# Gated delta-net decay: cumulative gate sums re-referenced to the tile midpoint, with an extra matrix for the gate-sum matmuls

A Trainium2 kernel in raw Bass, reviewed for correctness before it was run.

## The reference

~~~python
import jax, jax.numpy as jnp
from jax import lax
import numpy as np
D_MODEL = 1024
BATCH = 1
SEQ = 1024
DEPTH = 1
ATTN_HEAD_DIM = 64
ATTN_HEADS_PER_GROUP = 4
ATTN_GROUPS = ((128, 1), (512, 4), (2048, 16))
N_ATTN_GROUPS = 3
ATTN_HEADS = ATTN_HEADS_PER_GROUP * N_ATTN_GROUPS
ATTN_WIDTH = ATTN_HEADS * ATTN_HEAD_DIM
ATTN_OUT_WIDTH = ATTN_HEADS_PER_GROUP * ATTN_HEAD_DIM
ATTN_BLOCK = 128
DN_HEADS = 4
DN_HEAD_DIM = 128
DN_WIDTH = DN_HEADS * DN_HEAD_DIM
DN_CONV = 4
DN_CHUNK = 64
D_FF = 2816
FFN_CONV = 3
NORM_EPS = 1e-6
IN_SIZES = (ATTN_WIDTH, ATTN_WIDTH, ATTN_WIDTH,
            3 * DN_WIDTH,
            DN_HEADS, DN_HEADS,
            DN_WIDTH,
            D_MODEL, D_MODEL)
IN_WIDTH = sum(IN_SIZES)
kernel_name = "hybrid_dilated_attn_gated_deltanet_convglu"
def rms_norm(x, w):
    x32 = x.astype(jnp.float32)
    y = x32 * lax.rsqrt(jnp.mean(x32 * x32, axis=-1, keepdims=True) + NORM_EPS)
    return (y * w.astype(jnp.float32)).astype(x.dtype)
def l2_norm(x):
    return x * lax.rsqrt(jnp.sum(x * x, axis=-1, keepdims=True) + NORM_EPS)
def causal_dwconv(x, w):
    K = w.shape[0]
    S = x.shape[1]
    xp = jnp.pad(x, ((0, 0), (K - 1, 0), (0, 0)))
    return sum(xp[:, j:j + S] * w[j] for j in range(K))
def dilated_window_attention(q, k, v, window, dilation):
    B, S, H, Dh = q.shape
    span = window // dilation
    L = S // dilation
    nb = -(-L // ATTN_BLOCK)
    Lp = nb * ATTN_BLOCK
    Bp = B * dilation
    def to_blocks(t):
        t = t.astype(jnp.float32).reshape(B, L, dilation, H, Dh).transpose(0, 2, 1, 3, 4)
        t = t.reshape(Bp, L, H, Dh)
        t = jnp.pad(t, ((0, 0), (0, Lp - L), (0, 0), (0, 0)))
        return t.reshape(Bp, nb, ATTN_BLOCK, H, Dh)
    qb, kb, vb = to_blocks(q), to_blocks(k), to_blocks(v)
    def band_keys(t):
        prev = jnp.pad(t[:, :-1], ((0, 0), (1, 0), (0, 0), (0, 0), (0, 0)))
        return jnp.concatenate([prev, t], axis=2)
    kw, vw = band_keys(kb), band_keys(vb)
    s = jnp.einsum('bnqhd,bnkhd->bnhqk', qb, kw) * (Dh ** -0.5)
    blk = jnp.arange(nb)[:, None] * ATTN_BLOCK
    qpos = blk + jnp.arange(ATTN_BLOCK)[None, :]
    kpos = blk - ATTN_BLOCK + jnp.arange(2 * ATTN_BLOCK)[None, :]
    rel = qpos[:, :, None] - kpos[:, None, :]
    valid = (rel >= 0) & (rel <= span) & (kpos[:, None, :] >= 0)
    s = jnp.where(valid[None, :, None], s, -jnp.inf)
    m = jnp.max(s, axis=-1, keepdims=True)
    p = jnp.exp(s - m)
    den = jnp.sum(p, axis=-1)
    o = jnp.einsum('bnhqk,bnkhd->bnqhd', p, vw) / jnp.swapaxes(den, 2, 3)[..., None]
    lse = jnp.swapaxes(m[..., 0] + jnp.log(den), 2, 3)
    o = o.reshape(Bp, Lp, H, Dh)[:, :L].reshape(B, dilation, L, H, Dh)
    o = o.transpose(0, 2, 1, 3, 4).reshape(B, S, H, Dh)
    lse = lse.reshape(Bp, Lp, H)[:, :L].reshape(B, dilation, L, H)
    lse = lse.transpose(0, 2, 1, 3).reshape(B, S, H)
    return o, lse
def gated_delta_rule_chunked(q, k, v, g, beta):
    B, S, H, dk = q.shape
    dv = v.shape[-1]
    C = DN_CHUNK
    N = S // C
    def chunk(t):
        return t.reshape(B, N, C, H, -1).transpose(0, 3, 1, 2, 4)
    qc, kc, vc = chunk(q), chunk(k), chunk(v)
    gc = jnp.cumsum(g.reshape(B, N, C, H).transpose(0, 3, 1, 2), axis=-1)
    bc = beta.reshape(B, N, C, H).transpose(0, 3, 1, 2)[..., None]
    kb, vb = kc * bc, vc * bc
    incl = jnp.tril(jnp.ones((C, C), dtype=bool))
    strict = jnp.tril(jnp.ones((C, C), dtype=bool), -1)
    decay = jnp.exp(jnp.where(incl, gc[..., :, None] - gc[..., None, :], -jnp.inf))
    M = jnp.where(strict, jnp.einsum('bhncd,bhnjd->bhncj', kb, kc) * decay, 0.0)
    A = jnp.eye(C, dtype=jnp.float32) + M
    rhs = jnp.concatenate([vb, kb * jnp.exp(gc)[..., None]], axis=-1)
    uw = lax.linalg.triangular_solve(A, rhs, left_side=True, lower=True, unit_diagonal=True)
    u, w = uw[..., :dv], uw[..., dv:]
    qk = jnp.einsum('bhncd,bhnjd->bhncj', qc, kc) * decay
    q_dec = qc * jnp.exp(gc)[..., None]
    k_dec = kc * jnp.exp(gc[..., -1:] - gc)[..., None]
    g_last = jnp.exp(gc[..., -1])
    def step(state, inp):
        u_i, w_i, qk_i, qd_i, kd_i, gl_i = inp
        v_new = u_i - jnp.einsum('bhcd,bhde->bhce', w_i, state)
        o_i = (jnp.einsum('bhcd,bhde->bhce', qd_i, state)
               + jnp.einsum('bhcj,bhje->bhce', qk_i, v_new))
        state = state * gl_i[..., None, None] + jnp.einsum('bhcd,bhce->bhde', kd_i, v_new)
        return state, o_i
    xs = tuple(jnp.moveaxis(t, 2, 0) for t in (u, w, qk, q_dec, k_dec, g_last))
    state0 = jnp.zeros((B, H, dk, dv), dtype=jnp.float32)
    _, o = lax.scan(step, state0, xs)
    return o.transpose(1, 0, 3, 2, 4).reshape(B, S, H, dv)
def hybrid_mixer(xn, w_in, dn_conv_w, dn_a_log, dn_dt_bias, dn_onorm_w, w_pa, w_pb, w_o):
    B, S, _ = xn.shape
    proj = xn @ w_in
    split_at = [int(i) for i in np.cumsum(IN_SIZES)[:-1]]
    aq, ak, av, dqkv, dbeta, da, dz, gate_a, gate_b = jnp.split(proj, split_at, axis=-1)
    hs = (B, S, N_ATTN_GROUPS, ATTN_HEADS_PER_GROUP, ATTN_HEAD_DIM)
    aq, ak, av = aq.reshape(hs), ak.reshape(hs), av.reshape(hs)
    outs, lses = [], []
    for gi, (window, dilation) in enumerate(ATTN_GROUPS):
        o_g, lse_g = dilated_window_attention(aq[:, :, gi], ak[:, :, gi], av[:, :, gi], window, dilation)
        outs.append(o_g)
        lses.append(lse_g)
    alpha = jax.nn.softmax(jnp.stack(lses, axis=0), axis=0)
    o_a = jnp.sum(alpha[..., None] * jnp.stack(outs, axis=0), axis=0)
    o_a = o_a.reshape(B, S, ATTN_OUT_WIDTH).astype(xn.dtype)
    dqkv = jax.nn.silu(causal_dwconv(dqkv, dn_conv_w)).astype(jnp.float32)
    dq, dk, dv = jnp.split(dqkv, 3, axis=-1)
    hd = (B, S, DN_HEADS, DN_HEAD_DIM)
    dq = l2_norm(dq.reshape(hd)) * (DN_HEAD_DIM ** -0.5)
    dk = l2_norm(dk.reshape(hd))
    dv = dv.reshape(hd)
    beta = jax.nn.sigmoid(dbeta.astype(jnp.float32))
    g = -jnp.exp(dn_a_log.astype(jnp.float32)) * jax.nn.softplus(
        da.astype(jnp.float32) + dn_dt_bias.astype(jnp.float32))
    o_b = gated_delta_rule_chunked(dq, dk, dv, g, beta)
    o_b = rms_norm(o_b, dn_onorm_w) * jax.nn.silu(dz.astype(jnp.float32).reshape(hd))
    o_b = o_b.reshape(B, S, DN_WIDTH).astype(xn.dtype)
    y = jax.nn.sigmoid(gate_a) * (o_a @ w_pa) + jax.nn.sigmoid(gate_b) * (o_b @ w_pb)
    return y @ w_o
def conv_glu_ffn(xn, w_up, conv_w, conv_b, w_down):
    h = causal_dwconv(xn @ w_up, conv_w) + conv_b
    gate, val = jnp.split(h, 2, axis=-1)
    return (jax.nn.silu(gate) * val) @ w_down
def setup_inputs(seed: int = 0) -> dict:
    key = jax.random.key(seed)
    ks = jax.random.split(key, 20)
    f32 = jnp.float32
    def nrm(k, shape, scale):
        return jax.random.normal(k, shape, f32) * scale
    dt = jnp.exp(jax.random.uniform(ks[5], (DEPTH, DN_HEADS), f32)
                 * (jnp.log(0.1) - jnp.log(0.001)) + jnp.log(0.001))
    return {
        "x": nrm(ks[0], (BATCH, SEQ, D_MODEL), 1.0),
        "norm1_w": 1.0 + nrm(ks[1], (DEPTH, D_MODEL), 0.02),
        "w_in": nrm(ks[2], (DEPTH, D_MODEL, IN_WIDTH), D_MODEL ** -0.5),
        "dn_conv_w": nrm(ks[3], (DEPTH, DN_CONV, 3 * DN_WIDTH), DN_CONV ** -0.5),
        "dn_a_log": jnp.log(jax.random.uniform(ks[4], (DEPTH, DN_HEADS), f32, 1.0, 16.0)),
        "dn_dt_bias": dt + jnp.log(-jnp.expm1(-dt)),
        "dn_onorm_w": 1.0 + nrm(ks[6], (DEPTH, DN_HEAD_DIM), 0.02),
        "w_pa": nrm(ks[7], (DEPTH, ATTN_OUT_WIDTH, D_MODEL), ATTN_OUT_WIDTH ** -0.5),
        "w_pb": nrm(ks[8], (DEPTH, DN_WIDTH, D_MODEL), DN_WIDTH ** -0.5),
        "w_o": nrm(ks[9], (DEPTH, D_MODEL, D_MODEL), D_MODEL ** -0.5),
        "norm2_w": 1.0 + nrm(ks[10], (DEPTH, D_MODEL), 0.02),
        "w_up": nrm(ks[11], (DEPTH, D_MODEL, 2 * D_FF), D_MODEL ** -0.5),
        "ffn_conv_w": nrm(ks[12], (DEPTH, FFN_CONV, 2 * D_FF), FFN_CONV ** -0.5),
        "ffn_conv_b": nrm(ks[13], (DEPTH, 2 * D_FF), 0.01),
        "w_down": nrm(ks[14], (DEPTH, D_FF, D_MODEL), D_FF ** -0.5),
        "final_norm_w": 1.0 + nrm(ks[15], (D_MODEL,), 0.02),
    }
def reference(x, norm1_w, w_in, dn_conv_w, dn_a_log, dn_dt_bias, dn_onorm_w, w_pa, w_pb, w_o,
              norm2_w, w_up, ffn_conv_w, ffn_conv_b, w_down, final_norm_w):
    for l in range(DEPTH):
        h = x + hybrid_mixer(rms_norm(x, norm1_w[l]), w_in[l], dn_conv_w[l], dn_a_log[l],
                             dn_dt_bias[l], dn_onorm_w[l], w_pa[l], w_pb[l], w_o[l])
        x = h + conv_glu_ffn(rms_norm(h, norm2_w[l]), w_up[l], ffn_conv_w[l], ffn_conv_b[l], w_down[l])
    return rms_norm(x, final_norm_w)
_drawn_inputs = setup_inputs
def setup_inputs(seed=0):
    import zlib
    import numpy as np
    out = dict(_drawn_inputs(seed))
    spreads = {}
    factors = {'norm1_w': 4.433,
     'dn_onorm_w': 7.956,
     'norm2_w': 13.966,
     'ffn_conv_b': 27.247,
     'final_norm_w': 8.183}
    for name, (base, spread) in spreads.items():
        noise = np.random.default_rng([zlib.crc32(name.encode()), seed]).standard_normal(out[name].shape)
        drawn = base * np.exp(spread * noise) if base else spread * noise
        out[name] = __import__('jax').numpy.asarray(drawn.astype(out[name].dtype))
    for name, factor in factors.items():
        out[name] = (out[name] * factor).astype(out[name].dtype)
    return out
~~~

## The kernel before

This version passed the check below.

Parts that the change does not touch are left out, as marked.

~~~python
from contextlib import ExitStack
import concourse.bass as bass
from concourse import mybir
F32 = mybir.dt.float32
F32R = mybir.dt.float32r
ALU = mybir.AluOpType
ACT = mybir.ActivationFunctionType
AX = mybir.AxisListType.X
P = 128
S = 1024
D = 1024
NT = S // P
KT = D // P
HALF = 512
EPS = 1e-6
DH = 64
AH = 4
GROUPS = ((128, 1), (512, 4), (2048, 16))
NG = len(GROUPS)
AW = NG * AH * DH
AO = AH * DH
OC = DH + 2
ATT_SCALE = DH ** -0.5
NEG = -1.0e30
NH = 4
DK = 128
DW = NH * DK
CONV = 4
BASE = 16
NBLK = P // BASE
LEVELS = (4, 5, 6)
NBR = (AO + DW) // P
FF = 2816
FT = FF // P
FCONV = 3
COL_Q, COL_K, COL_V = 0, AW, 2 * AW
COL_DN = 3 * AW
COL_BA = COL_DN + 3 * DW
COL_Z = COL_BA + 2 * NH
COL_GATE = COL_Z + DW
OL_AT, OH_AT, PRAW_AT, LAST_ROW_AT = 158880, 183456, 208288, 224672
PT_FFN = 0
PT_BIAS = FCONV * 2 * FT
PT_DN = PT_BIAS + 2 * FT
PT_N2 = PT_DN + CONV * 3 * NH
PT_COLS = PT_N2 + KT
# ... lines 47 to 71 left out
OFF_PE = ("nv", "load", "ml", "sv0", "sv1", "sv2", "ts", "tl", "ex")
def att_units():
    return [(g, i) for g in range(NG) for i in range(NT)]
FIRST_DIRECT = NT - 1
def mixer_schedule(jobs):
# ... lines 77 to 82 left out
    GAP = {"a_qk": 3, "a_pT": 2, "a_pv": 1}
# ... lines 84 to 146 left out
def build(nc, x, norm1_w, w_in, dn_conv_w, dn_a_log, dn_dt_bias, dn_onorm_w, w_pa, w_pb, w_o,
# ... lines 148 to 151 left out
    conv_d = nc.dram_tensor("conv_d", [4 * NH, P, S], F32, kind="Internal").ap()
    og_d = nc.dram_tensor("og_d", [NG, S, AH * OC], F32, kind="Internal").ap()
    ob_d = nc.dram_tensor("ob_d", [NH, P, S], F32, kind="Internal").ap()
    gate_d = nc.dram_tensor("gate_d", [2 * KT, P, S], F32, kind="Internal").ap()
    h_d = nc.dram_tensor("h_d", [S, D], F32, kind="Internal").ap()
    glu_d = nc.dram_tensor("glu_d", [FT, P, S], F32, kind="Internal").ap()
    gsum_d = nc.dram_tensor("gsum_d", [FT, P, HALF], F32, kind="Internal").ap()
    rows_d = nc.dram_tensor("rows_d", [2, NT, NH * P], F32, kind="Internal").ap()
    m_d = nc.dram_tensor("m_d", [NT, NBLK, NH, BASE, BASE], F32, kind="Internal").ap()
    t_d = nc.dram_tensor("t_d", [NT, NBLK, NH, 2, BASE, BASE], F32, kind="Internal").ap()
    with ExitStack() as top:
        top.enter_context(nc.allow_non_contiguous_dma(reason="a few small parameter rows"))
        def sem(name):
            return top.enter_context(nc.semaphore(name))
        def psum(name, cols=HALF):
            return top.enter_context(nc.psum_tensor(name, [P, cols], F32))
        def sb(ctx, name, shape, dt=F32):
            return ctx.enter_context(nc.sbuf_tensor(name, shape, dt))
# ... lines 170 to 197 left out
class UpRoom:
    def __init__(self, nc, sem, xh, xh_at, xl, xl_at, ring, s_raw, base):
        KB = 1024
        half = KT // 2
        def at(name, shape, offset, dt=F32):
            return nc.alloc_sbuf_tensor_at(name, shape, dt, offset=offset)
        self.t_at = base
# ... lines 205 to 276 left out
    def high(self, nc, act, t, q):
# ... lines 278 to 280 left out
        else:
            self.wait_raw(act, t)
        nc.scalar.activation(self.vh[q], self.source(t, q), ACT.Copy).then_inc(self.s_vhi, 1)
    def low(self, nc, pool, t, q):
        pool.wait_ge(self.s_vhi, 7 * (t - 1) + q + 1)
# ... lines 286 to 289 left out
def load_branch_columns(eng, raw, m, w_pa2, w_pb2, loaded):
    cols = slice(m * P, (m + 1) * P)
    load_columns(eng, raw[:, 0:AO // P, :], w_pa2[:, cols], loaded)
    load_columns(eng, raw[:, AO // P:NBR, :], w_pb2[:, cols], loaded)
def norm_head(nc, sem, xd, norm1_w, norm2_w, dn_conv_w, ffn_conv_w, ffn_conv_b, ident, ones, prm, small,
              xs, xn, junk, n1w, stage, tps, prm_ps, acc, xh, xl, w_in2, ring, m_ring, s_x):
    ss, ms, rstd, mhalf = small[:, 0:8], small[:, 8:16], small[:, 16:24], small[:, 24:32]
# ... lines 297 to 329 left out
    def scalar(act):
# ... lines 331 to 336 left out
        def high(i):
            act.wait_ge(s_tr, i + 1)
            nc.scalar.activation(xh[:, :, i * P:(i + 1) * P], tps[i % 2].rearrange("p (k c) -> p k c", k=KT),
                                 ACT.Copy).then_inc(s_hi, 1)
        square(0)
        square(1)
        square(2)
        for i in range(NT):
            high(i)
            if i == 0:
                act.wait_ge(m_raw[0], 16)
                nc.scalar.activation(wh[:, 0, :, 0:2 * NH], raw[:, 0, :, 0:2 * NH], ACT.Copy).then_inc(m_whi, 1)
            if i + 3 < NT:
                square(i + 3)
            if i == 2:
                act.wait_ge(m_raw[1], 16)
                nc.scalar.activation(wh[:, 1], raw[:, 1], ACT.Copy).then_inc(m_whi, 1)
    def constants(pool):
        nc.gpsimd.memset(mhalf, -0.5).then_inc(s_id, 1)
        nc.gpsimd.memset(ones[:], 1.0).then_inc(s_id, 1)
        nc.gpsimd.memset(ident[:], 0.0).then_inc(s_id, 1)
        pool.wait_ge(s_id, 3)
# ... lines 359 to 448 left out
HALVES = ((0, HALF), (HALF, S))
def mixer(nc, sem, sb, acc, bank_ab, att_ps, ident, ones, prm, small, xh, xl, xd,
# ... lines 451 to 455 left out
    NJ = len(jobs)
# ... lines 457 to 505 left out
    with ExitStack() as ctx:
        rows_at = [nc.sbuf_base + j * D * 4 for j in range(3)]
        U = sb(ctx, "U", [P, P])
        Ls = sb(ctx, "Ls", [P, P])
        lmask = sb(ctx, "lmask", [P, len(LEVELS), P])
        bmask = sb(ctx, "bmask", [P, NBLK])
# ... lines 512 to 515 left out
        dtb = sb(ctx, "dtb", [P, NH])
        g_all = sb(ctx, "g_all", [P, NT, NH])
        beta = sb(ctx, "beta", [P, NT, NH])
        dec = sb(ctx, "dec", [P, 3, NT, NH])
# ... lines 520 to 532 left out
        O = sb(ctx, "O", [P, AH, OC])
        assert nc.sbuf_base >= rows_at[-1] + D * 4
        mx = sb(ctx, "mx", [P, 2, AH])
        cbs2 = [sb(ctx, f"cbs{j}", [P, 4, NG, AH]) for j in range(2)]
        cbm2 = [sb(ctx, f"cbm{j}", [P, 4, AH]) for j in range(2)]
        rows_at.append(nc.sbuf_base)
        ckqk1 = sb(ctx, "ckqk1", [P, 2 * NH, P])
        rows_at.append(nc.sbuf_base)
        ckv, ckz = sb(ctx, "ckv", [P, NH, P]), sb(ctx, "ckz", [P, NH, P])
        rows_at.append(nc.sbuf_base)
        oo = sb(ctx, "d_o_on", [P, 2, NH, P])
        o1, on = oo[:, 0], oo[:, 1]
        rows_at.append(nc.sbuf_base)
        PT = sb(ctx, "PT", [P, AH * 2, P])
        gates_at = nc.sbuf_base
        XB, vb, KQd, DTr, Pb, X1, Ub, St = (
            sb(ctx, "d_" + name, [P, NH, P]) for name in
            ("kb_kbT", "vb_R", "KQd", "DTr", "P", "T_vn", "U", "S"))
        y_at = nc.sbuf_base
        kd1, WT1 = sb(ctx, "d_kd1", [P, NH, P]), sb(ctx, "d_WT1", [P, NH, P])
        assert y_at == gates_at + 4 * S * 4 and nc.sbuf_base == y_at + S * 4
        ol_at = nc.sbuf_base
        WT0, kd0 = sb(ctx, "d_WT0", [P, NH, P]), sb(ctx, "d_kd0", [P, NH, P])
        ckqk = [sb(ctx, "ckqk0", [P, 2 * NH, P]), ckqk1]
        kd, WT = [kd0, kd1], [WT0, WT1]
        assert nc.sbuf_base == ol_at + 2 * S * 4
        V = [sb(ctx, f"V{j}", [P, NT, AH, DH + 1]) for j in range(2)]
        vt = sb(ctx, "vt", [P, S])
        sc = sb(ctx, "sc", [P, AH, 2 * P])
        with ExitStack() as early:
            cs = sb(early, "cs", [P, 2, S])
            so = sb(early, "so", [P, 2, S])
            sqb = sb(early, "sqb", [P, S])
            bas = sb(early, "bas", [P, S])
            bat = sb(early, "bat", [P, 6, NT, 2 * NH])
            fold = sb(early, "fold", [P, 2 * NH])
            rows_t = [sb(early, f"rows_t{j}", [P, P]) for j in range(2)]
        oh_at = ol_at + NBR * S * 4
        qk = [sb(ctx, "qk0", [P, 4, S])]
        praw_at = nc.sbuf_base
        assert praw_at >= oh_at + NBR * S * 4
        qk.append(sb(ctx, "qk1", [P, 4, S]))
        rows_at.append(nc.sbuf_base)
        stage_o = sb(ctx, "o_stage", [P, 2, NH, P])
        spread = stage_o[:].rearrange("p a h c -> p (a h c)").rearrange("p (a h c) -> p a h c", a=2, h=NH)
        oh = nc.alloc_sbuf_tensor_at("g_oh", [P, NBR, S], F32R, offset=oh_at)
        ol = nc.alloc_sbuf_tensor_at("g_ol", [P, NBR, S], F32R, offset=ol_at)
        gates = nc.alloc_sbuf_tensor_at("g_gates", [P, 2, 2, S], F32, offset=gates_at)
        cb = [qk[1][:, j, 0:NG * AH * OC].rearrange("p (g h c) -> p g h c", g=NG, h=AH) for j in range(2)]
        gate = [qk[1][:, 2 + j, :] for j in range(2)]
        ocb = PT[:, 0:2, :].rearrange("p a c -> p (a c)")
        def a_part(t, c):
            return t[:, DW // P:NBR, c * P:(c + 1) * P]
        def b_part(t, c):
            return t[:, 0:DW // P, c * P:(c + 1) * P]
        def bc(ap):
            return ap.unsqueeze(2).to_broadcast([P, NH, P])
        def bh(ap):
            return ap.unsqueeze(1).to_broadcast([P, NH, P])
        xs = [qk[i // 4][:, i % 4, :] for i in range(NT)]
        xn = [sc[:].rearrange("p a c -> p (a c)"), PT[:].rearrange("p a c -> p (a c)")]
        n1w = oo[:].rearrange("p a h c -> p (a h c)")
        stage = V[0][:].rearrange("p i h c -> p (i h c)")[0:2 * FT, 0:9 * P].rearrange("p (j c) -> p j c", c=P)
        (h_sync, h_scalar, h_consts, h_powers, h_vector, h_tensor), s_prm, s_ident = norm_head(
            nc, sem, xd, norm1_w, norm2_w, dn_conv_w, ffn_conv_w, ffn_conv_b, ident, ones, prm, small,
            xs, xn, vt[:], n1w, stage, [att_ps[:, :], bank_ab[:, :]], acc[1][:, HALF:HALF + PT_COLS], acc,
            xh, xl, w_in2, ring, m_ring, s_rows)
        A4 = bank_a[:, :].rearrange("p (h c) -> p h c", h=NH)
        B4 = bank_b[:, :].rearrange("p (h c) -> p h c", h=NH)
        att0 = att_ps[:, 0:HALF]
        att4 = att_ps[:, :].rearrange("p (h c) -> p h c", h=AH)
        def dilated(ap, g):
# ... lines 605 to 737 left out
                    sp.wait_ge(s_obst, 16 * (c + 1))
                    if c >= 2:
                        sp.wait_ge(s_obl, ob_no[("osplit", c - 2)])
                    sp.dma_start(stage_o[:, c % 2], ob_d[:, :, c * P:(c + 1) * P].rearrange("h p c -> p h c")
                                 ).then_inc(s_ostage[c % 2], 16)
                if kind == "gload":
                    m = it[1]
                    sp.wait_ge(s_a, a_taken[("so", NT - 1)])
                    sp.wait_ge(s_gst[m], 16 * (KT // 2 + 1))
                    sp.dma_start(gates[:, m], gate_d.rearrange("(j m) p c -> m p j c", j=2)[m]
                                 ).then_inc(s_gate[m], 16)
        def x_gpsimd(pool):
            g = nc.gpsimd
            steps = 0
            h_consts(pool)
            def step(ins):
                nonlocal steps
                steps += 1
                ins.then_inc(s_const, 1)
                pool.wait_ge(s_const, steps)
            step(g.memset(U[:], 1.0))
            step(g.memset(Ls[:], 1.0))
            step(g.memset(hp64[:], -0.5))
            step(g.affine_select(out=U[:], in_=U[:], compare_op=ALU.is_ge, fill=0.0, base=0, pattern=[[1, P]],
                                 channel_multiplier=-1))
            step(g.affine_select(out=Ls[:], in_=Ls[:], compare_op=ALU.is_gt, fill=0.0, base=0, pattern=[[-1, P]],
                                 channel_multiplier=1))
            g.memset(tiny[:], 0.0).then_inc(s_tri, 1)
            h_powers(pool)
            step(g.memset(lmask[:], 0.0))
            for n, lv in enumerate(LEVELS):
                size = 1 << lv
                nb = P // (2 * size)
                v = lmask[:, n, :].rearrange("p (b t s) -> p b t s", t=2, s=size)[:, :, 0, :]
                step(g.memset(v, 1.0))
                step(g.affine_select(out=v, in_=v, compare_op=ALU.is_ge, fill=0.0, base=-size,
                                     pattern=[[-2 * size, nb], [0, size]], channel_multiplier=1))
                step(g.affine_select(out=v, in_=v, compare_op=ALU.is_gt, fill=0.0, base=2 * size,
                                     pattern=[[2 * size, nb], [0, size]], channel_multiplier=-1))
            step(g.memset(bmask[:], 1.0))
            step(g.affine_select(out=bmask[:], in_=bmask[:], compare_op=ALU.is_ge, fill=0.0, base=0,
                                 pattern=[[-BASE, NBLK]], channel_multiplier=1))
            step(g.affine_select(out=bmask[:], in_=bmask[:], compare_op=ALU.is_gt, fill=0.0, base=BASE,
                                 pattern=[[BASE, NBLK]], channel_multiplier=-1))
            step(g.memset(sol[:], 0.0))
            step(g.affine_select(out=sol[:, 0], in_=sol[:, 0], compare_op=ALU.not_equal, fill=1.0, base=0,
                                 pattern=[[1, BASE], [-1, BASE]], channel_multiplier=0))
            step(g.memset(amask[:], 0.0))
            step(g.affine_select(out=amask[:], in_=amask[:], compare_op=ALU.is_ge, fill=NEG, base=0,
                                 pattern=[[1, 2 * P]], channel_multiplier=-1))
            step(g.affine_select(out=amask[:], in_=amask[:], compare_op=ALU.is_ge, fill=NEG, base=P,
                                 pattern=[[-1, 2 * P]], channel_multiplier=1))
            step(g.memset(dmask[:], 0.0))
            step(g.affine_select(out=dmask[:], in_=dmask[:], compare_op=ALU.is_ge, fill=NEG, base=0,
                                 pattern=[[-1, P]], channel_multiplier=1))
            step(g.affine_select(out=dmask[:, 0:64], in_=dmask[:, 0:64], compare_op=ALU.is_ge, fill=NEG, base=63,
                                 pattern=[[0, 64]], channel_multiplier=-1))
            step(g.memset(St[:], 0.0))
            pool.wait_ge(s_prm, 1)
            for j in range(2):
                step(g.memset(V[j][:, :, :, DH:DH + 1], 1.0))
            g.memset(O[:, :, DH + 1], 0.0).then_inc(s_masks, 1)
            def out_norm(c):
# ... lines 801 to 871 left out
        def x_scalar(act):
            g = nc.scalar
            h_scalar(act)
            for it in items:
                kind = it[0]
                if kind == "w":
# ... lines 878 to 880 left out
                    if 2 <= n < NJ:
                        act.wait_ge(s_raw[n % 2], 16 * (n // 2 + 1))
                        g.activation(wh[:, n % 2], raw[:, n % 2], ACT.Copy).then_inc(s_whi, 1)
                    if n >= NJ:
                        act.wait_ge(g_raw[n % 2], 32)
                        g.activation(wh[:, n % 2, 0:NBR], raw[:, n % 2, 0:NBR], ACT.Copy).then_inc(g_whi, 1)
                if kind == "evac":
                    n = it[1]
# ... lines 889 to 893 left out
                    if jk == "ba":
                        g.activation(bas[0:4 * NH, :], a[0:4 * NH, :], ACT.Copy).then_inc(s_taken, 1)
                    if jk == "conv":
                        if t == 0:
                            act.wait_ge(s_prm, 1)
                        w = PT_DN + (CONV - 1) * 3 * NH + t
                        g.activation(cs[:, conv_no[n] % 2, :], a[:], ACT.Copy,
                                     scale=prm[:, w:w + 1]).then_inc(s_tap0, 1)
                    if jk == "z":
                        m = conv_no[n]
                        act.wait_ge(s_cst[m % 2], 16 * ((m - 1) // 2))
                        g.activation(so[:, m % 2, :], a[:], ACT.Silu).then_inc(s_taken, 1)
                    if jk in ("q", "k"):
# ... lines 907 to 914 left out
                        g.activation(residues(qk[grp % 2][:, (0 if jk == "q" else 2) + t % 2, :], grp),
                                     dilated(a[:], grp), ACT.Copy).then_inc(s_taken, 1)
                    if jk == "v":
                        if t:
                            act.wait_ge(s_atpe, att_no[("vT", t - 1)])
                        g.activation(residues(vt[:], t // 2), dilated(a[:], t // 2), ACT.Copy).then_inc(s_taken, 1)
                    if jk == "gate":
                        if t == 0:
                            act.wait_ge(s_atpe, att_no[("a_qk", (1, NT - 1))])
                        if t >= 2:
                            act.wait_ge(s_gst[t % 2], 16 * (t // 2))
                        g.activation(gate[t % 2], a[:], ACT.Sigmoid).then_inc(s_taken, 1)
                if kind == "silu":
                    n, m = it[1], conv_no[it[1]]
                    act.wait_ge(s_taken, n + 1)
                    if m > 2:
                        act.wait_ge(s_cst[m % 2], 16 * ((m - 1) // 2))
                        act.wait_ge(s_sqr, min(m - 2, 2 * NH))
                    g.activation(so[:, m % 2, :], cs[:, m % 2, :], ACT.Silu).then_inc(s_silu, 1)
                if kind == "gates":
                    act.wait_ge(s_small, 48)
                    act.wait_ge(s_link, 2)
                    g.activation(beta[:], bat[:, 0, :, 0:NH], ACT.Sigmoid).then_inc(s_bact, 1)
                    g.activation(bat[:, 3, :, 0:NH], bat[:, 1, :, 0:NH], ACT.Abs).then_inc(s_bact, 1)
                    act.wait_ge(s_bact, 2)
                    g.activation(bat[:, 4, :, 0:NH], bat[:, 3, :, 0:NH], ACT.Exp, scale=-1.0).then_inc(s_bact, 1)
                    g.activation(bat[:, 3, 0, NH:2 * NH], alog[:], ACT.Exp).then_inc(s_bact, 1)
                    act.wait_ge(s_link, 4)
                    g.activation(bat[:, 5, :, 0:NH], bat[:, 4, :, 0:NH], ACT.Ln).then_inc(s_bact, 1)
                if kind == "gatesum":
                    act.wait_ge(s_atpe, att_no[it])
                    g.activation(g_all[:].rearrange("p c h -> p (c h)"), att0[:, 0:NT * NH], ACT.Copy, scale=-1.0)
                    g.activation(rows_t[0][0:NT * NH, :], att0[0:NT * NH, P:2 * P], ACT.Copy, scale=-1.0)
                    g.activation(dec[:].rearrange("p a c h -> p (a c h)"), att0[:, 0:3 * NT * NH],
                                 ACT.Exp).then_inc(s_attk, 1)
                if kind == "rowsT":
                    act.wait_ge(s_atpe, att_no[it])
                    g.activation(rows_t[1][0:NT * NH, :], att0[0:NT * NH, 0:P], ACT.Copy).then_inc(s_attk, 1)
                if kind == "dn":
                    name, c = it[1:]
                    if name == "kkD":
                        act.wait_ge(s_gu, 2 * c + 1)
                        for h in range(NH):
                            ins = g.activation(DTr[:, h, :], DTr[:, h, :], ACT.Exp, bias=g_all[:, c, h:h + 1])
                        ins.then_inc(s_gu, 1)
                    if name == "vn":
                        act.wait_ge(s_dn, dn_done[(name, c)])
                        g.activation(X1[:], A4, ACT.Copy).then_inc(s_a, 1)
                if kind == "a_qk":
                    grp, i = it[1]
                    nk = P * len(key_tiles(grp, i))
                    act.wait_ge(s_nm, unit_no[it[1]])
                    for q in range(AH):
                        last = g.activation(sc[:, q, 0:nk], sc[:, q, 0:nk], ACT.Exp, bias=mx[:, 1, q:q + 1],
                                            scale=ATT_SCALE)
                    last.then_inc(s_p, 1)
                if kind == "a_pT":
                    nb = AH * len(key_tiles(*it[1]))
                    act.wait_ge(s_atpe, att_no[it])
                    g.activation(PT[:, 0:nb, :].rearrange("p b c -> p (b c)"), att_ps[:, 0:nb * P],
                                 ACT.Copy).then_inc(s_attk, 1)
                if kind == "cmbA":
                    i = it[1]
                    cbs = cbs2[i % 2]
                    act.wait_ge(s_cd, i + 1)
                    g.activation(cbs[:, 1], cbs[:, 0], ACT.Exp, scale=ATT_SCALE).then_inc(s_ce, 1)
                if kind == "cmbT":
                    i = it[1]
                    act.wait_ge(s_atpe, att_no[it])
                    g.activation(a_part(oh, i), att0[:, 0:2 * P].rearrange("p (a c) -> p a c", a=2),
                                 ACT.Copy).then_inc(s_oah, 1)
                if it in ob_no:
                    c = it[-1]
# ... lines 988 to 993 left out
                    source = stage_o[:, c % 2] if kind == "osplit" else ckz[:]
                    g.activation(b_part(oh, c), source, ACT.Copy).then_inc(s_obh, 1)
        def x_vector(dve):
            g = nc.vector
# ... lines 998 to 1005 left out
            def variance(c):
# ... lines 1007 to 1009 left out
                dve.wait_ge(s_ov, 2 * c + 1)
                g.tensor_scalar(tiny[:, 1, :], tiny[:, 1, :], EPS, None, ALU.add).then_inc(s_ov, 1)
            m_, t_ = m16[0:NBLK * NH], sol[0:NBLK * NH, 0]
            half = BASE // 2
            diag = half * BASE + half
            def strided(ap, start, *dims):
                return bass.AP(tensor=ap.tensor, offset=ap.offset + start, ap=[list(ap.ap[0]), *map(list, dims)])
            def solve(part, c):
                if part == 0:
# ... lines 1019 to 1034 left out
                else:
                    link(g.tensor_tensor(pr, strided(t_, diag, [BASE, half], [0, half], [1, half]),
                                         strided(t_, half * BASE, [0, half], [1, half], [BASE, half]), ALU.mult))
                    link(g.reduce_sum(low, pr, AX))
                    g.tensor_copy(sol[0:NBLK * NH, 1].rearrange("p j i -> p i j"), t_).then_inc(s_sol, 1)
            g.tensor_tensor(fold[:], ident[:, 0:2 * NH], ident[:, 2 * NH:4 * NH], ALU.add).then_inc(s_fold, 1)
            for it in items:
# ... lines 1042 to 1145 left out
                if kind == "a_qk":
# ... lines 1147 to 1154 left out
                    link(g.reduce_max(mx[:, 0, :], sc[:, :, 0:nk], AX))
                    g.tensor_scalar(mx[:, 1, :], mx[:, 0, :], -ATT_SCALE, None, ALU.mult).then_inc(s_nm, 1)
                if kind == "a_pv":
                    u = unit_no[it[1]]
# ... lines 1159 to 1161 left out
                    g.tensor_copy(O[:, :, 0:DH + 1],
                                  att0[:, 0:AH * (DH + 1)].rearrange("p (h c) -> p h c", h=AH)).then_inc(s_attk, 1)
                    g.tensor_copy(O[:, :, DH + 1].rearrange("p (i a) -> p a i", a=2),
                                  mx[:, 0, :].rearrange("p (a i) -> p a i", a=2)).then_inc(s_o, 1)
# ... lines 1166 to 1193 left out
                if kind == "cmbT":
                    i = it[1]
                    dve.wait_ge(s_oah, i + 1)
                    g.tensor_tensor(a_part(ol, i), att0[:, 0:2 * P].rearrange("p (a c) -> p a c", a=2),
                                    a_part(oh, i).bitcast(F32), ALU.subtract).then_inc(s_attk, 1)
        def x_tensor(pe):
            t_ = nc.tensor
            h_tensor(pe)
            def each_head(out4, lhs, rhs, transpose=False):
                for h in range(NH):
                    r = ident[:] if rhs is None else rhs[:, h, :]
                    if transpose:
                        last = t_.transpose(out4[:, h, :], lhs[:, h, :], ident[:])
                    else:
                        last = t_.matmul(out4[:, h, :], lhs[:, h, :], r, start=True, stop=True)
                return last
            for it in items:
# ... lines 1211 to 1218 left out
                    if jobs[n][0] == "ba":
                        mm = product2(nc, acc[n % 2][0:4 * NH, :], wh[:, n % 2, k, 0:4 * NH], xh[:, k, :], xl[:, k, :],
                                      halves, k == 0, k == KT - 1)
                    else:
                        mm = product3(nc, acc[n % 2], wh[:, n % 2, k, :], wl[:, n % 2, k, :], xh[:, k, :],
                                      xl[:, k, :], halves, k == 0, k == KT - 1)
                    if k == KT - 1:
                        mm.then_inc(s_acc, 1)
                if kind == "ssq":
                    t = it[1]
                    pe.wait_ge(s_sqr, t + 1)
                    for c in range(NT):
                        last = t_.matmul(bank_b[:, t * NT + c:t * NT + c + 1], sqb[:, c * P:(c + 1) * P],
                                         ones[:, 0:1], start=True, stop=True)
                    last.then_inc(s_ssq, 1)
                if it in att_no:
                    if att_no[it] > 1:
                        pe.wait_ge(s_attk, att_no[it] - 1)
                if kind == "gates":
                    pe.wait_ge(s_fold, 1)
                    pe.wait_ge(s_taken, 1)
                    for c in range(NT):
                        last = t_.matmul(att0[:, c * 2 * NH:(c + 1) * 2 * NH], bas[0:4 * NH, c * P:(c + 1) * P],
                                         fold[0:4 * NH, :], start=True, stop=True)
                    last.then_inc(s_atpe, 1)
                if kind == "gatesum":
                    pe.wait_ge(s_tri, 1)
                    for j, m in enumerate((U, Ls, ones)):
                        last = t_.matmul(att0[:, j * NT * NH:(j + 1) * NT * NH], m[:],
                                         g_all[:].rearrange("p c h -> p (c h)"), start=True, stop=True)
                    last = t_.matmul(att0[0:NT * NH, P:2 * P], g_all[:].rearrange("p c h -> p (c h)"), U[:],
                                     start=True, stop=True)
                    last.then_inc(s_atpe, 1)
                if kind == "rowsT":
                    pe.wait_ge(s_scale, 1)
                    t_.matmul(att0[0:NT * NH, 0:P], nbr[:].rearrange("p c h -> p (c h)"), ident[:], start=True,
                              stop=True).then_inc(s_atpe, 1)
                if kind == "vT":
                    pe.wait_ge(s_taken, job_no[("v", it[1])] + 1)
                    for i in range(NT):
                        last = t_.transpose(att_ps[:, i * P:(i + 1) * P], vt[:, i * P:(i + 1) * P], ident[:])
                    last.then_inc(s_atpe, 1)
                if kind == "a_qk":
                    grp, i = it[1]
                    tiles = key_tiles(grp, i)
                    keys = slice(tiles[0] * P, (tiles[-1] + 1) * P)
                    for h in (0, 2, 1, 3):
                        rows = slice((h % 2) * DH, (h % 2 + 1) * DH)
                        last = t_.matmul(att4[:, slot(h), 0:P * len(tiles)],
                                         qk[grp % 2][rows, h // 2, i * P:(i + 1) * P],
                                         qk[grp % 2][rows, 2 + h // 2, keys], start=True, stop=True)
                    last.then_inc(s_atpe, 1)
                if kind == "a_pT":
                    grp, i = it[1]
                    nb = len(key_tiles(grp, i))
                    pe.wait_ge(s_p, unit_no[it[1]])
                    for q in range(AH):
                        for b in range(nb):
                            j = q * nb + b
                            last = t_.transpose(att_ps[:, j * P:(j + 1) * P], sc[:, q, b * P:(b + 1) * P], ident[:])
                    last.then_inc(s_atpe, 1)
                if kind == "a_pv":
                    grp, i = it[1]
                    tiles = key_tiles(grp, i)
                    for h in range(AH):
                        for b, tile in enumerate(tiles):
                            last = t_.matmul(att0[:, h * (DH + 1):(h + 1) * (DH + 1)],
                                             PT[:, slot(h) * len(tiles) + b, :], V[grp % 2][:, tile, h, :],
                                             start=b == 0, stop=b == len(tiles) - 1)
                    last.then_inc(s_atpe, 1)
                if kind == "cmbT":
                    pe.wait_ge(s_co, it[1] + 1)
                    for j in range(2):
                        last = t_.transpose(att0[:, j * P:(j + 1) * P], ocb[:, j * P:(j + 1) * P], ident[:])
                    last.then_inc(s_atpe, 1)
                if kind == "dn" and it[1] not in OFF_PE:
# ... lines 1295 to 1301 left out
                    if name == "kt":
# ... lines 1303 to 1305 left out
                        pe.wait_ge(s_ckqk[c % 2], 16 * (c // 2 + 1))
                        last = each_head(A4, kc, None, True)
                    if name == "kkD":
                        pe.wait_ge(s_a, a_taken[("kt", c)])
                        last = each_head(A4, kc, XB)
                    if name == "vq":
                        pe.wait_ge(s_ckv, 16 * (c + 1))
                        each_head(A4, kc, qc)
                        last = each_head(B4, ckv, None, True)
                    if name[0] == "P":
                        pe.wait_ge(s_ex, 2 * c + 2)
# ... lines 1317 to 1346 left out
def merge_and_project(nc, sem, acc, every, ident, small, prm, xh, xl, w_pa2, w_pb2, w_o2, places, ready,
                      gate_d, xd, h_d, w_up2, ring, g_ring, u_ring, ups):
    ss, ms, rstd, mhalf = small[:, 0:8], small[:, 8:16], small[:, 16:24], small[:, 24:32]
    NA, NB = AO // P, DW // P
    NW = NBR
    PAIR = 2
# ... lines 1353 to 1357 left out
    NJ = len(mixer_jobs())
# ... lines 1359 to 1417 left out
    def m_scalar(act):
        def split(m):
            act.wait_ge(s_raw[slot(m)], 32 * (m // 2 + 1))
            act.wait_ge(s_pb, m - 1)
            nc.scalar.activation(wh[:, slot(m), 0:NW], raw[:, slot(m), 0:NW], ACT.Copy).then_inc(s_whi, 1)
        def split_w(half, k):
            act.wait_ge(s_praw[k // PAIR], 16 * (half + 1))
            nc.scalar.activation(ph[k], praw[:, k, :], ACT.Copy).then_inc(s_phi, 1)
        for m in range(KT):
            if 0 < m < KT - 1:
# ... lines 1428 to 1432 left out
            act.wait_ge(s_y2, m + 1)
            nc.scalar.activation(xh[:, m, :], yt[:], ACT.Copy).then_inc(s_yh, 1)
        act.wait_ge(s_pb, KT)
        for k in range(2 * NA, KT):
# ... lines 1437 to 1443 left out
        for j in range(2):
            act.wait_ge(u_raw[0], 32)
            nc.scalar.activation(wh[:, j], raw[:, j], ACT.Copy).then_inc(u_whi, 1)
        for st in range(NT + 1):
            if st < NT:
# ... lines 1449 to 1453 left out
            if st:
                act.wait_ge(s_f, 2 * st)
                nc.scalar.activation(xh[:, :, (st - 1) * P:st * P], xf[st - 1], ACT.Copy).then_inc(s_hi, 1)
        def whole(n, full):
            act.wait_ge(ups.s_full, full)
            nc.scalar.activation(ups.th[n][:], ups.tf[n][:], ACT.Copy).then_inc(ups.s_high, 1)
        act.wait_ge(s_mm, NT)
        ups.high(nc, act, 1, 0)
# ... lines 1462 to 1501 left out
    def m_vector(dve):
# ... lines 1503 to 1529 left out
        for st in range(NT):
# ... lines 1531 to 1538 left out
            if st >= 2:
                dve.wait_ge(s_tr, st - 1)
            nc.vector.tensor_scalar(xn[st % 2], h[st][:, :], rstd[:, st:st + 1], None, ALU.mult).then_inc(s_xn, 1)
        weigh(NT - 1)
        half = KT // 2
# ... lines 1544 to 1644 left out
def ffn(nc, sem, sb, mixed, merged, merged_banks, acc, bank_ab, att_ps, every, prm, small, xh, xl, w_up2, w_dn2, h_d, glu_d, gsum_d, final_norm_w,
# ... lines 1646 to 1652 left out
    NHALF = D // HALF
    LAST = FT - 1
    NP = 7
    KH = FT // 2
    NTH = NT // 2
    TAIL = 3
    RING = 4
    NS = NP * KH
# ... lines 1661 to 1676 left out
    HQ = ("00", "01", "10", "11")
# ... lines 1678 to 1680 left out
    KB = 1024
# ... lines 1682 to 1729 left out
    with nc.Block() as block:
# ... lines 1731 to 1808 left out
        def _(act):
            x_scalar(act)
            m_scalar(act)
            def tap0(t, j):
# ... lines 1813 to 1820 left out
                nc.scalar.activation(cv[:, j, :], banks(t)[j][:], ACT.Identity, bias=prm[:, b:b + 1],
                                     scale=prm[:, w:w + 1]).then_inc(s_tap0, 1)
            def silu(t):
                act.wait_ge(s_taken, 2 * t + 1)
                nc.scalar.activation(cv[:, 0, :], cv[:, 0, :], ACT.Silu).then_inc(s_silu, 1)
            def first_copy(t):
                act.wait_ge(s_prod, NP * (t - 1) + 1)
                nc.scalar.activation(ups.one, banks(t)[0][:, 0:HALF], ACT.Copy).then_inc(s_one, 1)
            def split(n):
                p, kk = steps[n]
# ... lines 1831 to 1835 left out
                for what, to, src in (("w", w_high[:, n % RING, :], w_raw(n)), ("glu", g_high[:, n % RING, :], glu_raw(n))):
                    if (what, p, kk) in sum_no and not (what == "w" and p == 0):
                        act.wait_ge(s_comb, sum_no[what, p, kk])
                    nc.scalar.activation(to, src, ACT.Copy).then_inc(s_high, 1)
            def square(late, st):
                act.wait_ge(s_sum, (late_end if late else early_end)[st])
# ... lines 1842 to 1846 left out
            def keep(i):
                act.wait_ge(s_sum, add_no[0, i, "00"])
                if i == 0:
                    act.wait_ge(s_prod, NP * LAST)
                nc.scalar.activation(running[:, i, :], row_banks(0)[i], ACT.Copy).then_inc(s_one, 1)
            def scale_first(st):
                act.wait_ge(s_rstd, st + 1)
                act.wait_ge(s_first, square_no[0, st])
                e = early(st)
                nc.scalar.activation(h[st][:, e, :], h[st][:, e, :], ACT.Copy,
                                     scale=rstd[:, st:st + 1]).then_inc(s_y, 1)
            tap0(0, 0)
            for t in range(1, FT):
# ... lines 1860 to 2155 left out
_OUTS = [((1, S, D), "float32")]
_INS = ["x", "norm1_w", "w_in", "dn_conv_w", "dn_a_log", "dn_dt_bias", "dn_onorm_w", "w_pa", "w_pb", "w_o",
        "norm2_w", "w_up", "ffn_conv_w", "ffn_conv_b", "w_down", "final_norm_w"]
def kernel(**inputs):
# ... lines 2160 to 2165 left out
    for name in _INS:
        a = _np.ascontiguousarray(inputs[name])
        arrays[f"in_{name}_dram"] = a
        args.append(nc.dram_tensor(f"in_{name}_dram", a.shape, _mybir.dt.from_np(a.dtype), kind="ExternalInput").ap())
    for i, (shape, dtype) in enumerate(_OUTS):
        dt = _mybir.dt.from_np(_np.dtype(dtype))
        args.append(nc.dram_tensor(f"out_{i}_dram", shape, dt, kind="ExternalOutput").ap())
# ... lines 2173 to 2176 left out
~~~

## The change

The decay matrix of the delta rule needs only differences of cumulative log-gates, and those sums grow large over a tile of 128 tokens. The change builds another matrix, `Um`, equal to `U` with 1 subtracted in its first 64 rows. A matmul with it gives the cumulative sum minus its value at token 63. The per-partition bias `g_all` and the broadcast rows in `rows_t[0]` now come from `Um`, which keeps both operands smaller and loses fewer bits in the subtraction. The absolute factors in `dec` still come from `U`, `Ls` and `ones`.

~~~diff
--- before.py
+++ after.py
@@ -573,8 +573,9 @@
         assert praw_at >= oh_at + NBR * S * 4
         qk.append(sb(ctx, "qk1", [P, 4, S]))
         rows_at.append(nc.sbuf_base)
         stage_o = sb(ctx, "o_stage", [P, 2, NH, P])
+        Um = nc.alloc_sbuf_tensor_at("Um", [P, P], F32, offset=rows_at[-1])
         spread = stage_o[:].rearrange("p a h c -> p (a h c)").rearrange("p (a h c) -> p a h c", a=2, h=NH)
         oh = nc.alloc_sbuf_tensor_at("g_oh", [P, NBR, S], F32R, offset=oh_at)
         ol = nc.alloc_sbuf_tensor_at("g_ol", [P, NBR, S], F32R, offset=ol_at)
         gates = nc.alloc_sbuf_tensor_at("g_gates", [P, 2, 2, S], F32, offset=gates_at)
@@ -761,8 +762,10 @@
             step(g.affine_select(out=U[:], in_=U[:], compare_op=ALU.is_ge, fill=0.0, base=0, pattern=[[1, P]],
                                  channel_multiplier=-1))
             step(g.affine_select(out=Ls[:], in_=Ls[:], compare_op=ALU.is_gt, fill=0.0, base=0, pattern=[[-1, P]],
                                  channel_multiplier=1))
+            step(g.tensor_copy(Um[:], U[:]))
+            step(g.tensor_scalar(Um[0:P // 2, :], U[0:P // 2, :], -1.0, None, ALU.add))
             g.memset(tiny[:], 0.0).then_inc(s_tri, 1)
             h_powers(pool)
             step(g.memset(lmask[:], 0.0))
             for n, lv in enumerate(LEVELS):
@@ -942,9 +945,9 @@
                     act.wait_ge(s_link, 4)
                     g.activation(bat[:, 5, :, 0:NH], bat[:, 4, :, 0:NH], ACT.Ln).then_inc(s_bact, 1)
                 if kind == "gatesum":
                     act.wait_ge(s_atpe, att_no[it])
-                    g.activation(g_all[:].rearrange("p c h -> p (c h)"), att0[:, 0:NT * NH], ACT.Copy, scale=-1.0)
+                    g.activation(g_all[:].rearrange("p c h -> p (c h)"), att0[:, 3 * NT * NH:4 * NT * NH], ACT.Copy, scale=-1.0)
                     g.activation(rows_t[0][0:NT * NH, :], att0[0:NT * NH, P:2 * P], ACT.Copy, scale=-1.0)
                     g.activation(dec[:].rearrange("p a c h -> p (a c h)"), att0[:, 0:3 * NT * NH],
                                  ACT.Exp).then_inc(s_attk, 1)
                 if kind == "rowsT":
@@ -1242,12 +1245,12 @@
                                          fold[0:4 * NH, :], start=True, stop=True)
                     last.then_inc(s_atpe, 1)
                 if kind == "gatesum":
                     pe.wait_ge(s_tri, 1)
-                    for j, m in enumerate((U, Ls, ones)):
+                    for j, m in enumerate((U, Ls, ones, Um)):
                         last = t_.matmul(att0[:, j * NT * NH:(j + 1) * NT * NH], m[:],
                                          g_all[:].rearrange("p c h -> p (c h)"), start=True, stop=True)
-                    last = t_.matmul(att0[0:NT * NH, P:2 * P], g_all[:].rearrange("p c h -> p (c h)"), U[:],
+                    last = t_.matmul(att0[0:NT * NH, P:2 * P], g_all[:].rearrange("p c h -> p (c h)"), Um[:],
                                      start=True, stop=True)
                     last.then_inc(s_atpe, 1)
                 if kind == "rowsT":
                     pe.wait_ge(s_scale, 1)
~~~

## The check

The check is the build for the chip, then a run in the instruction-level simulator with its race detector on. The run must end, and the outputs must be finite and agree with the reference within bounds. The ways it can end:

A. it passes
B. a data race: two accesses to the same memory (SBUF, PSUM or DRAM) that nothing orders, a PSUM bank conflict among them
C. a semaphore race: a wait that different increments can meet, or an increment or clear that is not ordered with a wait and can change what the wait sees
D. deadlock or hang: instructions wait on each other for ever, whether the build finds the cycle, the simulator stops, or the run times out
E. NaN or inf turns up in an output or on the way
F. wrong values: finite, but they differ from the reference by more than the check allows
G. a read of memory that was never written or still holds another tile's data, or an access out of bounds
H. the build refuses the kernel: no space, an operand or instruction that the hardware rules do not allow, or a check of the builder such as low-precision accumulation
I. the chip stops the program with an error

## The review, before the run

**Meaning of Um.** `U[k, n]` is 1 where n >= k. `Um` copies it and then takes `U[0:P // 2, :]` minus 1. Rows 0 to 63 therefore hold 0 where n >= k and -1 where n < k.
- With `Um` as lhsT, output row n is gc[n] - gc[63] for every n, on both sides of the midpoint.
- With `g_all` as lhsT and `Um` as rhs, output `[32, 128]` holds the same quantity with (chunk, head) on partitions.
- Both consumers get the same shift per chunk and head, and both keep `scale=-1.0`.

**Does anything need the absolute sum?** This is the semantic risk. In `x_scalar` the `dn` branch is shown whole, and its only exponential is `kkD`: `g.activation(DTr[:, h, :], DTr[:, h, :], ACT.Exp, bias=g_all[:, c, h:h + 1])`. The other decay factors come from `dec`, which reads columns 0:96 and is unchanged. DTr is gc[col] - gc[partition], so the shift cancels.

The code that fills `DTr` before the exponential is not shown. It must already mask col < partition before the exp, because the unmasked exponent there is large and positive. An additive `NEG` mask, or a max against `g_all`, is invariant to the shift. A mask that relied on the sign of the row values would break, because the shifted sums take both signs. This is the place that deserves the least trust.

**Um's memory.** It lies at `rows_at[-1]`, the base recorded just before `stage_o`, so it covers the first 512 bytes per partition of `stage_o` and `spread`.
- The early tensors start where `qk0` starts, 191904, and take about 27168 bytes. They end near 219072, below 224672.
- `xs` is in `qk`, `xn` in `sc` and `PT`, `n1w` in `oo`, `stage` in `V[0]` and junk in `vt`. None of these visible norm-head buffers touches the area.
- `spread` is evidently filled from `rows_d`, which receives `rows_t`. That chain starts only after ACT has passed `act.wait_ge(s_atpe, att_no[it])` for gatesum. The increment sits on the last matmul, and PE completes matmuls in order. The overwrite of `Um` thus follows its last read through s_atpe, s_attk, the store's semaphore and the load.
- The `ob_d` loads into `stage_o` come later still.

**Um written before it is read.** Both new Pool instructions use `step`, which increments `s_const` and waits for the full count. The copy is therefore complete before the subtract. `g.memset(tiny[:], 0.0).then_inc(s_tri, 1)` is issued after both, and PE waits `s_tri` >= 1 before the gatesum matmuls.

**Semaphore counts.** `steps` is a running counter, so two extra steps shift its own waits consistently. No visible wait by another engine uses `s_const`; the masks are published through `s_masks`. Gatesum still gives one `s_atpe` and one `s_attk` increment.

**PSUM.** NT*NH = 32, so four products fill columns 0:128 of `att0`. The row product starts at `P` = 128, and there is no overlap. Each is a single matmul with `start=True, stop=True`, so clearing written-bits across the bank harms no open accumulation. ACT reads 96:128, which j = 3 writes on all 128 partitions.

**Same-buffer update of g_all.** PE reads it five times and then ACT overwrites it after the s_atpe wait, as before.

**Build.** `alloc_sbuf_tensor_at` is already used with overlapping areas. The offset is 4-byte aligned, and 224672 + 512 is inside 229376. Pool touches only SBUF, and copy and add with an immediate are ordinary elementwise work there.

**Numerics.** The entries 0, 1 and -1 add no multiplication error, and the centred sums have smaller magnitude. Masked entries near -1e30 still underflow to 0.

Chances: A 0.88, B 0.03, C 0.01, D 0.01, E 0.02, F 0.03, G 0.01, H 0.01, I 0.00.

Forecast: A

## The result

The version passed the check. It also gave the right result on a Trainium2 chip.

## An earlier try

An earlier version of this change failed with a data race:

~~~text
RaceCondition: Single-core race (core 0)
WRITE(qk1) without proper synchronization with prior op WRITE(Um) which is Pool instruction #15, but this WRITE is only synchronized with Pool instructions through #4. The current op is SDMA packets on HWDGE queue of SP (qSPDynamicHW) engines 0,1,2,3,4,5,6,7,8,9,10,11,12,13,14,15 (#9 on engine 0).
Prior Instruction I-3242 :  PL TensorCopy wait:S[m_const_step]>=5 out=[dt.float32@Um_set:[[128, 128], [1, 128]]] in=[dt.float32@U_set:[[128, 128], [1, 128]]]  update:S[m_const_step]++1
Current Instruction I-121 :  SP DMACopy out=[dt.float32@qk1_set+2048:[[4096, 128], [1, 1024]]] in=[dt.float32@in_x_dram_set+786432:[[1024, 128], [1, 1024]]] queue=qSPDynamicHW mode=Copy oob_is_err=True cce_op=AluOpType.bypass single_packet=False ant_dge_precooked=True  update:S[rows_loaded6]+=16
~~~

From that version to this one:

~~~diff
--- before.py
+++ after.py
@@ -561,26 +561,26 @@
         sc = sb(ctx, "sc", [P, AH, 2 * P])
         with ExitStack() as early:
             cs = sb(early, "cs", [P, 2, S])
             so = sb(early, "so", [P, 2, S])
             sqb = sb(early, "sqb", [P, S])
             bas = sb(early, "bas", [P, S])
             bat = sb(early, "bat", [P, 6, NT, 2 * NH])
             fold = sb(early, "fold", [P, 2 * NH])
             rows_t = [sb(early, f"rows_t{j}", [P, P]) for j in range(2)]
-            Um = sb(early, "Um", [P, P])
         oh_at = ol_at + NBR * S * 4
         qk = [sb(ctx, "qk0", [P, 4, S])]
         praw_at = nc.sbuf_base
         assert praw_at >= oh_at + NBR * S * 4
         qk.append(sb(ctx, "qk1", [P, 4, S]))
         rows_at.append(nc.sbuf_base)
         stage_o = sb(ctx, "o_stage", [P, 2, NH, P])
+        Um = nc.alloc_sbuf_tensor_at("Um", [P, P], F32, offset=rows_at[-1])
         spread = stage_o[:].rearrange("p a h c -> p (a h c)").rearrange("p (a h c) -> p a h c", a=2, h=NH)
         oh = nc.alloc_sbuf_tensor_at("g_oh", [P, NBR, S], F32R, offset=oh_at)
         ol = nc.alloc_sbuf_tensor_at("g_ol", [P, NBR, S], F32R, offset=ol_at)
         gates = nc.alloc_sbuf_tensor_at("g_gates", [P, 2, 2, S], F32, offset=gates_at)
         cb = [qk[1][:, j, 0:NG * AH * OC].rearrange("p (g h c) -> p g h c", g=NG, h=AH) for j in range(2)]
         gate = [qk[1][:, 2 + j, :] for j in range(2)]
         ocb = PT[:, 0:2, :].rearrange("p a c -> p (a c)")
         def a_part(t, c):
             return t[:, DW // P:NBR, c * P:(c + 1) * P]
~~~

## Which parts matter

Each of these was run through the same check:

- the change without its part at lines 765 to 765 (from `g.memset(tiny[:], 0.0).then_inc(s_tri, 1)`) of the kernel before: read memory that it had not written, or went out of bounds ("RuntimeError: Attempt to read data for sbuf tensor Um_84 (id: 113) accessed memory that's uninitialized")
- the change without its part at lines 946 to 946 (from `g.activation(g_all[:].rearrange("p c h -> p (c h)"), att0[:, 0:NT * NH`) of the kernel before: produced NaN or inf ("NonfiniteError: dt.float32@d_DTr_set:[[512, 128], [1, 128]]_acted has 2227 nonfinite elements, 13.592529296875%")

## Why

**Where Um lives.** This is the riskiest place, and an earlier try decides it. There, `Um = sb(early, "Um", [P, P])` stood last in the `early` scope.
- The `early` scope starts at 191904, where `qk0` also starts. The tensors before `Um` take 27168 bytes, so `Um` covered 219072 to 219584.
- `qk1` covers 208288 to 224672. `Um` therefore began 10784 bytes into it, at float 2696 of each partition.
- `xs = [qk[i // 4][:, i % 4, :] for i in range(NT)]` puts row 6 of the norm head at floats 2048 to 3071 of `qk1`.

The tool reports exactly that pair: Pool's `TensorCopy` into `Um`, and the load `qk1_set+2048` that increments `rows_loaded6`. The load is ordered with Pool only through instruction #4, while the copy is #15. Older `early` tensors could share these bytes, but this one is written by Pool among the constants, with nothing ordering it against the input loads.

**The new place.** `offset=rows_at[-1]` is 224672, the end of `qk1` and the start of `stage_o`, so no `xs` row overlaps it. In the code shown, the 512 bytes are free until `stage_o` or `spread` is filled.

The run without the two Pool writes stops on an uninitialised read of `Um_84`. When the product read it, at least part of that area had been written by nobody. Later writers follow gatesum: its last matmul carries `last.then_inc(s_atpe, 1)`, ACT waits for it, and only then writes `rows_t`. The fill of `spread` is left out; that it hangs on this chain rests on the race detector passing.

**Um before its reader.** The two Pool writes go through `step`. Five steps precede them, so the copy waits for 5 (as the tool text shows) and Pool waits for 6 before the subtract. `g.memset(tiny[:], 0.0).then_inc(s_tri, 1)` is issued after both, and PE has `pe.wait_ge(s_tri, 1)`. Placing the two writes below that memset would take them out of what the wait on `s_tri` proves (not run).

**Both operands shifted alike.** `Um` gives gc[n] - gc[63] to the bias `g_all` and to `rows_t[0]`, and the shift cancels in `DTr`. With `g_all` still read from `att0[:, 0:NT * NH]`, only one side is shifted.

That run gave 2227 nonfinite elements, 13.59 %, in one 128 x 128 head of `DTr`. In the reference the gates are negative, so an uncancelled -gc[63] raises the exponent, and `ACT.Exp` overflows fp32 above about 88. The read into `g_all` and the matrix of the row product must change together.

**PSUM.** Four products of NT * NH = 32 columns fill 0 to 127 of `att0`, and the row product starts at `P` = 128. A fifth matrix in the loop would overlap it (not run). `dec` still reads columns 0 to 95, the products of `U`, `Ls` and `ones`, so the absolute factors are unchanged.

Clearing by `start=True` does no harm. By the Trainium skill's PSUM page a first matmul clears the written-bits of the bank, not its data, and every product here is a single matmul.

**Not settled.** The code that fills `DTr` is left out, so the form of its mask is known only through the pass. No run shows how much accuracy the shift gains.

## On a chip

The Trainium skill's page "ScalarE: Activation LUTs" measures the chip's `ACT.Exp` up to 165 ULP off on [1,2), and the new exponents go through it. For this version a Trainium2 run is shown with the right result, so whether that error matters is settled for that run only.

## The review in hindsight

The forecast was right. The deciding step was the address count: "They end near 219072, below 224672", together with the check that `xs` lies in `qk`. The earlier try had placed `Um` at exactly 219072, inside `qk1`, and raced with row 6 of `xs`, so this was the right place to put numbers. The step on the shift, "Both consumers get the same shift per chunk and head", is confirmed by the overflow that appears when only one side is shifted.

There are two real flaws. The review took `rows_at[-1]` only as the base of `stage_o`. The list holds eight bases and the constant `LAST_ROW_AT` is the same 224672, so a later phase probably keeps a row there too; that user of the bytes was not weighed. Also, "Masked entries near -1e30 still underflow to 0" assumes the additive mask that the review had earlier called unseen.

## What to carry to other kernels

When a new constant is placed in memory that other tensors share, list every tensor whose byte range covers it, early input loads included, and find what orders each reader and writer of them with it; here one scope raced and another address 5600 bytes further on did not. When a reference point is subtracted from a cumulative sum, change every operand of the later difference in the same edit, since one unshifted side left the exponential with nonfinite values. Put the writes of a new constant, with a wait or an explicit drain between two that overlap, before the increment, on a compute instruction of the same engine, that its reader already waits for.
